# A change to a kernel

A Trainium2 kernel in raw Bass. Each change is traced through the code before it is run; then its result is given, and at the end why.

## The inputs

From the reference program:

~~~python
D_MODEL = 1024
BATCH = 1
SEQ = 256
DEPTH = 2
N_MIXERS = 2
N_HGRN_LAYERS = (DEPTH + 1) // 2
N_DSA_LAYERS = DEPTH // 2
HGRN_EXPAND = 128
HGRN_HEADS = D_MODEL // HGRN_EXPAND
HGRN_DK = HGRN_EXPAND
HGRN_DV = D_MODEL // HGRN_HEADS
HGRN_CHUNK = 32
ATT_HEADS = 16
ATT_HEAD_DIM = D_MODEL // ATT_HEADS
ATT_KV_HEADS = 2
ATT_GROUP = ATT_HEADS // ATT_KV_HEADS
IDX_HEADS = 8
IDX_HEAD_DIM = 64
TOPK_MAX = 256
Q_BLOCK = 128
DSA_SPLITS = (ATT_HEADS * ATT_HEAD_DIM, ATT_KV_HEADS * ATT_HEAD_DIM, ATT_KV_HEADS * ATT_HEAD_DIM,
              IDX_HEADS * IDX_HEAD_DIM, IDX_HEAD_DIM, IDX_HEADS)
DSA_IN_WIDTH = sum(DSA_SPLITS)
REL_BUCKETS = 32
REL_MAX_DIST = 128
D_FF = 2816
CONV_WIDTH = 3
EPS = 1e-6
NEG_BIG = -1e30
TINY = 1e-30
N_EVEN = (DEPTH + 1) // 2
N_ODD = DEPTH // 2
N_NORMS = 6
D_FF_2 = ((8 * D_MODEL // 3 + 127) // 128) * 128
FFN_RES = 0.5
SB_HEADS = 8
SB_HEAD_DIM = 64
SB_WIDTH = SB_HEADS * SB_HEAD_DIM
SB_BLOCK = 128
CONV_CH = D_MODEL // 2
def setup_inputs(seed=0):
    out = dict(first_inputs(seed))
    for name, value in second_inputs(seed + 1).items():
        if name != "x":
            out[name + "_2"] = value
    return out
def setup_inputs(seed=0):
    import zlib
    import numpy as np
    out = dict(_drawn_inputs(seed))
    spreads = {}
    factors = {'gla_b_gate_2': 8.0}
    for name, (base, spread) in spreads.items():
        noise = np.random.default_rng([zlib.crc32(name.encode()), seed]).standard_normal(out[name].shape)
        drawn = base * np.exp(spread * noise) if base else spread * noise
        out[name] = __import__('jax').numpy.asarray(drawn.astype(out[name].dtype))
    for name, factor in factors.items():
        out[name] = (out[name] * factor).astype(out[name].dtype)
    return out
~~~

## The kernel

This version passes the check below. Parts that the changes do not touch are left out, as marked.

~~~python
from contextlib import ExitStack
import math
import numpy as np
import concourse.bass as bass
from concourse import mybir
F32 = mybir.dt.float32
F32R = mybir.dt.float32r
BF16 = mybir.dt.bfloat16
U8 = mybir.dt.uint8
ALU = mybir.AluOpType
ACT = mybir.ActivationFunctionType
AX_X = mybir.AxisListType.X
P = 128
D = 1024
SEQ = 256
NTB = SEQ // P
NK = D // P
FF = 2816
SLAB = 256
NF = FF // SLAB
RING = 4
# ... lines 22 to 40 left out
LEVELS = [1, 2, 4, 8, 16, 32, 64]
DISTS = 3 * P
BIAS_ROWS = 16
WARM_HEADS = 3
EACH = [slice(c, c + 1, 1) for c in range(NK)]
# ... lines 46 to 51 stand in the diff
HGRN_PAIRS = ((0, 1), (2, 3), (0, 1), (2, 3))
GLA_PAIRS = ((3, 0), (1, 2), (3, 0))
NEXT_PIECES = (2, 2, 1, 2, 1)
HGRN_OUT, DSA_OUT, HYB_OUT, GLA_OUT = (2, 3, 0, 1), (0, 1, 2, 3), (0, 1, 2, 3), (1, 2, 3, 0)
FFN_SLOTS = [(2, 3, 0, 1), (0, 1, 2, 3), (2, 3, 0, 1), (0, 1, 2, 3), (2, 3, 0, 1), (1, 2, 3, 0)]
# ... lines 57 to 59 left out
def shape_constants():
    c = np.zeros((P, ZEROS), np.float32)
    i = np.arange(P)
    row, col = i[:, None], i[None, :]
    c[:, IDENT:IDENT + P] = np.eye(P)
    c[:, CAUSAL:CAUSAL + P] = np.where(col > row, NEG_BIG, 0.0)
    c[:, STRICT:STRICT + P] = np.where(row >= col, NEG_BIG, 0.0)
    c[:, TRI:TRI + P] = np.where(row >= col, -1.0, 0.0)
# ... lines 68 to 76 left out
    for n, m in enumerate(LEVELS):
        same = row // (2 * m) == col // (2 * m)
# ... lines 79 to 85 left out
    def __call__(self, sem, more=1):
        self.n[sem] = self.n.get(sem, 0) + more
        return self.n[sem]
class Uses:
# ... lines 90 to 92 left out
    def take(self, slot, dmas=1):
        u = self.uses[slot]
        self.uses[slot] += 1
        self.dmas[slot] += 16 * dmas
        return u, self.dmas[slot]
    def skip(self, slot, n):
        self.uses[slot] += n
        self.dmas[slot] += 16 * n
def build(nc, A, out):
    with ExitStack() as ctx:
        def sb(name, shape, dt=F32):
            return ctx.enter_context(nc.sbuf_tensor(name, shape, dt))
        def sem(name):
            return ctx.enter_context(nc.semaphore(name))
        raw = [sb(f"raw{s}", [P, 2048]) for s in range(RING)]
# ... lines 108 to 111 left out
        x_hi, x_lo = x_pair[:, :, 0, :], x_pair[:, :, 1, :]
# ... lines 113 to 120 left out
        ps = ctx.enter_context(nc.psum_tensor("ps", [P, 8, 512], F32))
# ... lines 122 to 141 left out
        def words(a, n):
            return arena[:, a:a + n]
# ... lines 144 to 182 left out
        def col(name, i=0):
            c = row_of[name] + i
            return cols[:, c:c + 1]
        raw_full = [sem(f"raw_full{s}") for s in range(RING)]
        hi_done = [sem(f"hi_done{s}") for s in range(RING)]
        slab_ready = [sem(f"slab_ready{s}") for s in range(RING)]
        slab_used = [sem(f"slab_used{s}") for s in range(RING)]
        x_in = [sem(f"x_in{tb}") for tb in range(NTB)]
        zeros_set, first_in, rows_in, tables_in = sem("zeros_set"), sem("first_in"), sem("rows_in"), sem("tables_in")
        rows_turned, cols_ready = sem("rows_turned"), sem("cols_ready")
# ... lines 193 to 199 left out
        xn_ready, turned, x_hi_done, x_ready = sem("xn_ready"), sem("turned"), sem("x_hi_done"), sem("x_ready")
        proj_free = [sem(f"proj_free{s}") for s in range(RING)]
# ... lines 202 to 221 left out
        ix_dots, ix_relu, ix_acc = sem("ix_dots"), sem("ix_relu"), sem("ix_acc")
        keys_zeroed = sem("keys_zeroed")
        at_mask, at_bias, at_qk, at_max, at_exp, at_tr, at_pt, at_pv = (
            sem("at_mask"), sem("at_bias"), sem("at_qk"), sem("at_max"), sem("at_exp"), sem("at_tr"), sem("at_pt"), sem("at_pv"))
        sb_z, sb_min, sb_ln, sb_sp, sb_rest, sb_w, sb_pv = (
# ... lines 227 to 233 stand in the diff
        def row_slab(w, r0):
            return w[bass.ds(r0, SLAB), :].rearrange("(c p) n -> p c n", p=P)
        def raw_cols(s, a=0, n=SLAB):
            return raw[s][:, :].rearrange("p (c n) -> p c n", c=NK)[:, :, a:a + n]
        def raw_rows(s):
            return raw[s][:, :].rearrange("p (c n) -> p c n", c=2)
        def wide_slab(w, c0, part):
            return w[part * 512:part * 512 + 512, bass.ds(c0, WIDE)].rearrange("(c p) n -> p c n", p=P)
        def raw_wide(s):
            return raw[s][:, :].rearrange("p (c n) -> p c n", c=HALF_K)
# ... lines 244 to 278 left out
        def hyb_views():
            return dict(
# ... lines 281 to 283 left out
                v=proj[:, 8:10, :], pad=words(5120, 4 * (SEQ + CONV_TAPS - 1)).rearrange("p (c t) -> p c t", c=4),
                co=words(6400, 1024).rearrange("p (c t) -> p c t", t=SEQ), cs=words(7424, 1024).rearrange("p (c t) -> p c t", t=SEQ),
                l=words(8448, 1536).rearrange("p (b n) -> p b n", b=4),
                sp=words(9984, 1536).rearrange("p (b n) -> p b n", b=4), w=words(11520, 1536).rearrange("p (b n) -> p b n", b=4))
        def sums_before(f):
            return f * (NF - 2) - min(f, 2)
# ... lines 290 to 295 stand in the diff
        def block_chunks(x, tb, g):
            return x[:, g, tb * P:tb * P + P]
        def v_of(la, tb, hd, dv):
            c = hd * dv
            return la["v"][:, c // SLAB, tb * SLAB + c % SLAB:tb * SLAB + c % SLAB + dv]
        @block.sync
        def _(sp):
            ring = Uses()
            def load(slot, pieces):
                u, _ = ring.take(slot, len(pieces))
                sp.wait_ge(slab_ready[slot], u + 1)
                for dst, src in pieces:
                    sp.dma_start(dst, src).then_inc(raw_full[slot], 16)
            def load_four_columns(w, c0, n):
                with sp.Fori(0, n) as i:
                    for s in range(RING):
                        sp.wait_ge(slab_ready[s], i + (ring.uses[s] + 1))
                        sp.dma_start(raw_cols(s), col_slab(w, i * (RING * SLAB) + (c0 + s * SLAB))).then_inc(raw_full[s], 16)
                for s in range(RING):
                    ring.skip(s, n)
            def load_four_wide(w, c0, n):
                with sp.Fori(0, n) as i:
                    for s in range(RING):
                        sp.wait_ge(slab_ready[s], i + (ring.uses[s] + 1))
                        sp.dma_start(raw_wide(s), wide_slab(w, i * (RING * SLAB) + (c0 + s // 2 * WIDE), s % 2))\
                            .then_inc(raw_full[s], 16)
# ... lines 322 to 329 left out
            def fetch_bias(piece):
                p0 = piece * BIAS_ROWS
                skewed = bass.AP(bias_dram.tensor, P - 1 - p0, [[DISTS - 1, BIAS_ROWS], [BIAS_ROWS * DISTS, ATT_HEADS], [1, SEQ]])
                sp.dma_start(bias_x[p0:p0 + BIAS_ROWS, :, :], skewed).then_inc(bias_in, 16)
            def load_ffn_and_bias(f):
# ... lines 335 to 341 left out
                for i in range(2, NF):
# ... lines 343 to 345 left out
                    if i == 2:
                        sp.wait_ge(bias_out, 16)
                        sp.wait_ge(h_ready, 2)
# ... lines 349 to 351 left out
            def load_ffn(f):
# ... lines 353 to 359 left out
                with sp.Fori(0, NF - 2) as i:
                    sp.wait_ge(slab_ready[c], i + (ring.uses[c] + 1))
                    sp.dma_start(raw_cols(c), col_slab(up, i * SLAB + 2 * SLAB)).then_inc(raw_full[c], 16)
                    sp.wait_ge(slab_ready[d], i + (ring.uses[d] + 1))
                    sp.dma_start(raw_cols(d), col_slab(up, i * SLAB + (FF + 2 * SLAB))).then_inc(raw_full[d], 16)
                    sp.wait_ge(slab_ready[a], i + (ring.uses[a] + 1))
                    sp.dma_start(raw_rows(a), row_slab(down, i * SLAB + SLAB)).then_inc(raw_full[a], 16)
                for s in (a, c, d):
                    ring.skip(s, NF - 2)
                load(b, [(raw_rows(b), row_slab(down, (NF - 1) * SLAB))])
            for tb in range(NTB):
                sp.dma_start(h[:, tb, :], A["x"][0, tb * P:tb * P + P, :]).then_inc(x_in[tb], 16)
            for s in range(RING):
                load(s, [(raw_cols(s), col_slab(hgrn_in, D + s * SLAB))])
            for p0, t, k, src in row_src[1:]:
                sp.dma_start(rows[p0:p0 + k, t, :], src).then_inc(rows_in, 16)
# ... lines 376 to 381 stand in the diff
            load_ffn_and_bias(0)
            ki = dsa_in[:, DSA_KI:DSA_KI + 64].rearrange("(c p) n -> p c n", p=P)
            load(0, [(raw_cols(0, 0, IDX_HEADS), col_slab(dsa_in, DSA_W, IDX_HEADS)),
                     (raw_cols(0, IDX_HEADS, P), col_slab(dsa_in, DSA_V, P))])
            load(1, [(raw_cols(1, 0, 64), ki), (raw_cols(1, 64, 64), ki)])
# ... lines 387 to 409 left out
            for tb in range(NTB):
                sp.wait_ge(h_ready, 2 * 11 - 1 + tb)
                sp.dma_start(out[0, tb * P:tb * P + P, :], h[:, tb, :]).then_inc(stored, 16)
            sp.wait_ge(stored, 16 * NTB)
        @block.gpsimd
        def _(pool):
            ring = Uses()
            def low(slot, u):
                pool.wait_ge(hi_done[slot], u + 1)
                pool.tensor_tensor(w_lo[slot][:, :], raw[slot][:, :], w_hi[slot][:, :].bitcast(F32), ALU.subtract)\
                    .then_inc(slab_ready[slot], 1)
            def low_one(slot):
                u, _ = ring.take(slot)
                low(slot, u)
            def low_four(n):
                with pool.Fori(0, n) as i:
                    for s in range(RING):
                        low(s, i + ring.uses[s])
                for s in range(RING):
                    ring.skip(s, n)
            def ffn_elsewhere(f):
                a, b, c, d = FFN_SLOTS[f]
                ring.skip(a, NF)
                ring.skip(b, 2)
                ring.skip(c, NF - 1)
# ... lines 435 to 444 stand in the diff
            low_four(1)
            for s in range(RING - 1):
                low_one(s)
            ring.skip(3, 1)
            ffn_elsewhere(0)
            for s, n in enumerate((3, 2, 2, 2)):
                ring.skip(s, n)
# ... lines 452 to 468 left out
            for s, n in ((0, 3), (1, 3), (2, 1), (3, 4)):
                ring.skip(s, n)
# ... lines 471 to 474 left out
        def _(act):
            ring, want = Uses(), Tally()
            made = [0] * RING
# ... lines 478 to 480 left out
            def high(slot, u, full):
                act.wait_ge(raw_full[slot], full)
                act.wait_ge(slab_used[slot], u + 1)
                act.activation(w_hi[slot][:, :], raw[slot][:, :], ACT.Copy).then_inc(hi_done[slot], 1)
            def high_one(slot, dmas=1):
                high(slot, *ring.take(slot, dmas))
            def high_part(slot, part):
                if part == 0:
                    u, full = ring.take(slot)
                    act.wait_ge(raw_full[slot], full)
                    act.wait_ge(slab_used[slot], u + 1)
# ... lines 492 to 501 left out
            def all_copied():
                for s in range(RING):
                    act.wait_ge(proj_free[s], made[s] + 1)
            def evacuate(s, dst, scale=1.0, func=ACT.Copy, bank=None):
                act.wait_ge(slab_used[s], ring.uses[s] + 1)
                ins = act.activation(dst, ps[:, 4 + s if bank is None else bank, :], func, scale=scale).then_inc(proj_free[s], 1)
                made[s] += 1
                return ins
            def evacuate_pair(pair, dst, func=ACT.Copy, banks=None):
                act.wait_ge(slab_used[pair[1]], ring.uses[pair[1]] + 1)
                for tb, s in enumerate(pair):
                    src = ps[:, 4 + s if banks is None else banks[tb], :].rearrange("p (j c) -> p j c", j=2)
                    act.activation(dst[:, :, tb * SLAB:tb * SLAB + SLAB], src, func).then_inc(proj_free[s], 1)
# ... lines 515 to 540 left out
            def product_half(tb, last, half, part):
# ... lines 542 to 545 left out
                else:
                    act.wait_ge(slab_used[last], ring.uses[last] + 1)
# ... lines 548 to 552 left out
            def split_block(tb, groups, gains, base=4, at={}):
                before = want(turned, NK // 2) - NK // 2
                for g, gain in zip(groups, gains):
                    if g.start in at:
                        at[g.start]()
                    act.wait_ge(turned, before + (g.stop + 1) // 2)
# ... lines 559 to 566 stand in the diff
                act.wait_ge(tok_done, f + 1)
                act.activation(ff_tok[:, 0, :], ps[:, 0, :], ACT.Copy).then_inc(tok_copied, 1)
                preload(ACT.Silu)
                if f == 2:
                    high_one(c_)
                high_one(d)
                act.wait_ge(slab_used[b_], ring.uses[b_] + 1)
                act.activation(ff_tok[:, 1, :], ps[:, 2, :], ACT.Copy).then_inc(tok_copied, 1)
                a0, c0, d0 = ring.uses[a], ring.uses[c_] - 1, ring.uses[d] - 1
                ma, mc, md = ring.dmas[a], ring.dmas[c_] - 16, ring.dmas[d] - 16
                def up_done(b, i):
# ... lines 578 to 581 left out
                    else:
                        act.wait_ge(slab_used[d], i + (d0 + 1))
                def start_gate(b, i, odd):
# ... lines 585 to 587 left out
                    if conv:
                        for g in range(2):
                            c = i * 2 + (row_of["ffn_conv_w"] + f_conv * 132 + 88 + g * 22 + b)
                            cb = i * 2 + (row_of["ffn_conv_b"] + f_conv * 44 + g * 22 + b)
                            ins = act.activation(ff_c[:, b, g, :], bank[:, g * SEQ:g * SEQ + SEQ], ACT.Identity,
                                                 bias=cols[:, bass.ds(cb, 1)], scale=cols[:, bass.ds(c, 1)])
# ... lines 594 to 599 left out
                def first_taps(g, i):
                    for b in range(2):
# ... lines 602 to 604 left out
                        act.activation(ff_c[:, b, g, :], ff_u[:, b, g, :], ACT.Identity, bias=cols[:, bass.ds(cb, 1)],
                                       scale=cols[:, bass.ds(c, 1)]).then_inc(first_tap[g][b], 1)
# ... lines 607 to 619 left out
                def split(b, i, last):
                    act.wait_ge(gt_done[b], i + (q0 + 2))
                    if b == 0:
                        if last:
                            act.wait_ge(slab_used[d], i + (d0 + 1))
                        else:
                            act.wait_ge(slab_used[a], i + (a0 + 1))
                    dst = x_hi if last else g_hi
                    act.activation(dst[:, b, :], ff_g[:, b, :], ACT.Copy).then_inc(gt_hi[b], 1)
# ... lines 629 to 661 left out
                ring.skip(a, NF - 1)
                ring.skip(c_, NF - 2)
                ring.skip(d, NF - 2)
                high_one(b_)
                if f < len(FFNS) - 1:
                    high_one(c_, NEXT_PIECES[f])
# ... lines 668 to 674 left out
                if f < len(FFNS) - 1:
                    high_one(d, NEXT_PIECES[f])
# ... lines 677 to 680 left out
            act.wait_ge(eps_set, 1)
            preload(ACT.Sqrt)
            for tb in range(NTB):
                square_first(tb)
            def columns(a, z, times):
# ... lines 686 to 695 stand in the diff
                high_one(s)
            def linear_attention(H, values, gates, groups, gains):
                for pair, j in values:
                    high_one(pair[0])
                    evacuate_pair(pair, la["v"][:, j:j + 2, :])
                    high_one(pair[1])
                gate = la["gate"].rearrange("p (s n) -> p s n", n=512)
                for pair, j in gates:
                    high_one(pair[0])
                    evacuate_pair(pair, gate[:, j:j + 2, :], ACT.Silu)
                    high_one(pair[1])
                preload(ACT.Sqrt)
                for tb in range(NTB):
# ... lines 709 to 712 left out
                    act.activation(head_std[:, tb * H:tb * H + H], head_ssq[:, tb * H:tb * H + H], ACT.Sqrt, scale=H / D,
                                   bias=eps_col).then_inc(la_std, 1)
                for tb in range(NTB):
                    split_block(tb, groups, gains)
            la = hgrn_views()
# ... lines 718 to 726 stand in the diff
            act.wait_ge(bias_vec_done, 1)
            link(act.activation(bias_vec[0:ATT_HEADS, :], ps[0:ATT_HEADS, 2, 0:DISTS], ACT.Copy, scale=-1.0))
            act.dma_start(bias_dram, bias_vec[0:ATT_HEADS, :].unsqueeze(1).broadcast_to([ATT_HEADS, BIAS_ROWS, DISTS]))\
                .then_inc(bias_out, 16)
            high_four(1)
            for s in range(RING):
                made[s] += 2
            two = list(zip(HGRN_PAIRS, (0, 2)))
            linear_attention(HG_HEADS, two, two, PAIRS, [col("hgrn_gate_norm")] * 4)
            def fetch_gain(src):
                act.dma_start(gain_row, src.unsqueeze(0).broadcast_to([P, D])).then_inc(gain_in, 16)
            def normed_ffn(f, norm, updates, conv=False, f_conv=0, after_out=True, last=None, half=False, gain=None, first=True):
# ... lines 739 to 742 left out
                if after_out and first:
                    high_one(a, 2)
                    high_one(b_, 2)
# ... lines 746 to 789 left out
            act.wait_ge(slab_used[0], ring.uses[0] + 1)
            for j in range(2):
                half = slice(64 * j, 64 * j + 64)
                ins = act.activation(dsa["k"][half, :, j, :], ps[half, 4, :].rearrange("p (g t) -> p g t", t=SEQ), ACT.Copy,
                                     scale=-64 ** -0.5)
            ins.then_inc(proj_free[0], 1)
# ... lines 796 to 822 left out
            for l in range(2):
# ... lines 824 to 837 left out
                if l == 0:
# ... lines 839 to 883 left out
                    for b in range(2):
                        act.activation(x_hi[:, 2 * b:2 * b + 2, :], ps[:, 4 + b, :].rearrange("p (c t) -> p c t", t=SEQ), ACT.Copy)\
                            .then_inc(x_hi_done, 1)
# ... lines 887 to 891 left out
                    def conv_high(c):
                        act.wait_ge(cv_silu, c + 1)
                        act.activation(x_hi[:, 4 + c, :], hyb["cs"][:, c, :], ACT.Copy).then_inc(x_hi_done, 1)
                    for c in range(4):
                        act.wait_ge(cv_back, c // 2 + 1)
                        act.activation(hyb["cs"][:, c, :], ps[:, 6 + c // 2, c % 2 * SEQ:c % 2 * SEQ + SEQ], ACT.Silu,
                                       bias=col("conv_ln_b_2", c), scale=col("conv_ln_g_2", c)).then_inc(cv_silu, 1)
# ... lines 899 to 904 left out
                else:
# ... lines 906 to 924 left out
                    act.activation(la["f"], la["x"], ACT.Exp, scale=1.0 / GLA_TAU).then_inc(gate_decay, 1)
# ... lines 926 to 940 left out
        def _(dve):
            used, made, want, lows = [0] * RING, [0] * RING, Tally(), Uses()
            def all_copied():
                for s in range(RING):
                    dve.wait_ge(proj_free[s], made[s] + 1)
# ... lines 946 to 950 left out
            def copy_product(s, at, parts=(P, 512), scale=1.0, bank=None):
                used[s] += 1
                made[s] += 1
                dve.wait_ge(slab_used[s], used[s] + 1)
                dst, src = arena[0:parts[0], at:at + parts[1]], ps[0:parts[0], 4 + s if bank is None else bank, 0:parts[1]]
                dve.tensor_scalar(dst, src, scale, None, ALU.mult).then_inc(proj_free[s], 1)
# ... lines 957 to 959 left out
            def copy_four(n, at):
                with dve.Fori(0, n) as i:
                    for s in range(RING):
                        dve.wait_ge(slab_used[s], i + (used[s] + 2))
                        dve.tensor_copy(arena[:, bass.ds(i * 2048 + (at + s * 512), 512)], ps[:, 4 + s, :]).then_inc(proj_free[s], 1)
                for s in range(RING):
                    used[s] += n
                    made[s] += n
# ... lines 968 to 970 left out
            def inverse_rms(tb):
                one = slice(tb, tb + 1)
# ... lines 973 to 975 left out
            def split_block(tb, groups, gains, base=4, at={}):
                for g, gain in zip(groups, gains):
                    if g.start in at:
                        at[g.start]()
                    if g.start % 2 == 0:
                        dve.wait_ge(x_hi_done, want(x_hi_done, 2 // (g.stop - g.start)))
                    dve.scalar_tensor_tensor(block_chunks(x_lo, tb, g), turned_chunks(tb, g, base), gain,
# ... lines 983 to 990 stand in the diff
                r = inverse_rms(tb)
                for half in range(2):
                    at = slice(half * 512, half * 512 + 512)
                    dve.tensor_scalar(xn[:, tb, at], h[:, tb, at], r, None, ALU.mult).then_inc(xn_ready, 1)
            def product_done(tb, last):
                if tb == 0:
                    dve.wait_ge(half_done, want(half_done))
                else:
                    dve.wait_ge(slab_used[last], used[last] + 1)
            def add_half(tb, last, half):
                at = slice(half * 512, half * 512 + 512)
# ... lines 1002 to 1009 left out
            def gain_half(tb, last, eps, half):
# ... lines 1011 to 1017 left out
                dve.tensor_tensor(xn[:, tb, at], flat(2 * tb + half), gain_row[:, at], ALU.mult).then_inc(y_gained, 1)
# ... lines 1019 to 1044 left out
            def low_one(slot):
                u, _ = lows.take(slot)
                dve.wait_ge(hi_done[slot], u + 1)
                dve.tensor_tensor(w_lo[slot][:, :], raw[slot][:, :], w_hi[slot][:, :].bitcast(F32), ALU.subtract)\
                    .then_inc(slab_ready[slot], 1)
            def low_part(slot, part):
# ... lines 1051 to 1055 left out
                if part == 1:
                    ins.then_inc(slab_ready[slot], 1)
            def lows_elsewhere(n):
                for s in range(RING):
                    lows.skip(s, n[s])
# ... lines 1061 to 1106 left out
            def ffn(conv, f_conv, f):
# ... lines 1108 to 1112 left out
                def low(slot, u):
                    dve.wait_ge(hi_done[slot], u)
                    dve.tensor_tensor(w_lo[slot][:, :], raw[slot][:, :], w_hi[slot][:, :].bitcast(F32), ALU.subtract)\
                        .then_inc(slab_ready[slot], 1)
                def gated(i, b, up):
# ... lines 1118 to 1120 left out
                    dve.tensor_tensor(ff_g[:, b, :], ff_s[:, b, :], up, ALU.mult).then_inc(gt_done[b], 1)
# ... lines 1122 to 1127 left out
                def sum_parts(i, g, b):
                    if g == 0 and b == 0:
                        dve.wait_ge(gate_half, i + (s0 - 1))
                    elif g == 0:
                        dve.wait_ge(slab_used[c_], i + (used[c_] + 1))
                    elif b == 0:
                        dve.wait_ge(up_half, i + f * (NF - 1))
                    else:
                        dve.wait_ge(slab_used[d], i + (used[d] + 1))
# ... lines 1137 to 1225 left out
            def linear_attention(la, H, dv, groups, gains, value_lows, elsewhere, low_after):
# ... lines 1227 to 1248 left out
                def next_level(n, g):
# ... lines 1250 to 1267 left out
                    dve.tensor_tensor(k_lo, k_lo, by_up, ALU.mult).then_inc(la_factors, 1)
                    if n < len(LEVELS) - 1:
                        dve.tensor_tensor(decay(n + 1, g), lower, upper, ALU.mult).then_inc(la_decay, 1)
                for g in range(2):
                    dve.tensor_tensor(group(qt, g), group(q, g), group(f, g), ALU.mult).then_inc(la_factors, 1)
# ... lines 1273 to 1275 left out
                for n in range(H // 2):
                    dve.wait_ge(la_scores, want(la_scores))
                    dve.tensor_tensor(by_head(scores, n), by_head(flat(n), 0),
                                      ident.unsqueeze(1).broadcast_to([P, 4, P]), ALU.mult).then_inc(la_masked, 1)
# ... lines 1280 to 1291 left out
                for tb in range(NTB):
# ... lines 1293 to 1301 left out
                    else:
                        split_block(0, groups, gains)
                    for hd in range(H):
                        c = hd * dv
                        ins = dve.scalar_tensor_tensor(
                            xn[:, tb, c:c + dv], ps[:, 2 * tb + c // 512, c % 512:c % 512 + dv], head_rstd[:, a + hd:a + hd + 1],
                            gate[:, c // SLAB, tb * SLAB + c % SLAB:tb * SLAB + c % SLAB + dv], ALU.mult, ALU.mult)
                        if hd % (H // 2) == H // 2 - 1:
                            ins.then_inc(xn_ready, 1)
                split_block(1, groups, gains)
            def low_of_banks(n):
                for b in range(n):
                    dve.wait_ge(x_hi_done, want(x_hi_done))
                    dve.tensor_tensor(x_lo[:, 2 * b:2 * b + 2, :], ps[:, 4 + b, :].rearrange("p (c t) -> p c t", t=SEQ),
                                      x_hi[:, 2 * b:2 * b + 2, :].bitcast(F32), ALU.subtract)\
                        .then_inc(x_ready, 1)
            for s in range(RING):
                dve.sem_inc(slab_ready[s], 1)
                dve.sem_inc(slab_used[s], 1)
                dve.sem_inc(proj_free[s], 1)
            for b in range(2):
                dve.sem_inc(gt_done[b], 1)
                for g in range(2):
                    dve.sem_inc(part_sum[g][b], 1)
            dve.wait_ge(first_in, 2 * 16)
# ... lines 1327 to 1336 stand in the diff
            lb_col = cols[:, row_of["hgrn_lower_bounds"]:row_of["hgrn_lower_bounds"] + NK]
            dve.tensor_tensor(lb_a, lb_col, lb_col, ALU.subtract).then_inc(lb_step, 1)
            dve.wait_ge(lb_step, 2)
            link(dve.reciprocal(lb_a, lb_b))
            link(dve.tensor_tensor(lb_b, lb_b, lb_a, ALU.mult))
            link(dve.tensor_tensor(lb, lb_b, lb_b, ALU.subtract))
            link(dve.tensor_scalar(one_minus_lb, lb, -1.0, 1.0, ALU.mult, ALU.add))
            la = hgrn_views()
            for s in range(RING):
                used[s] += 1
                made[s] += 1
            all_copied()
            for hd in range(HG_HEADS):
                f = la["f"][:, hd * SEQ:hd * SEQ + SEQ]
                ins = dve.tensor_scalar(f, f, one_minus_lb[:, hd:hd + 1], lb[:, hd:hd + 1], ALU.mult, ALU.add)
            link(ins)
            link(dve.tensor_scalar(la["f"], la["f"], TINY, None, ALU.max))
            for hd in range(HG_HEADS):
                k = la["k"][:, hd * SEQ:hd * SEQ + SEQ]
                ins = dve.tensor_scalar(k, k, one_minus_lb[:, hd:hd + 1], None, ALU.mult)
# ... lines 1357 to 1375 left out
            dve.wait_ge(slab_used[0], used[0] + 1)
            weights_values = ps[:, 0, 0:NTB * (IDX_HEADS + P)].rearrange("p (b n) -> p b n", b=NTB)
            dve.tensor_copy(dsa["w"].rearrange("p (b n) -> p b n", b=NTB), weights_values[:, :, 0:IDX_HEADS])
            dve.tensor_copy(dsa["v"], weights_values[:, :, IDX_HEADS:IDX_HEADS + P]).then_inc(proj_free[0], 1)
# ... lines 1380 to 1392 left out
            for tb in range(NTB):
                S = (tb + 1) * P
                score = dsa["score"][:, tb, 0:S]
                for hd in range(IDX_HEADS):
# ... lines 1397 to 1400 left out
                    if hd == 0:
                        dve.tensor_scalar(score, r, w, None, ALU.mult).then_inc(ix_acc, 1)
                    else:
                        dve.wait_ge(ix_acc, tb * IDX_HEADS + hd)
                        dve.scalar_tensor_tensor(score, r, w, score, ALU.mult, ALU.add).then_inc(ix_acc, 1)
            low_one(0)
            dve.wait_ge(ix_acc, NTB * IDX_HEADS)
            for tb in range(NTB):
# ... lines 1409 to 1420 left out
                dve.tensor_tensor(diag, diag, const[:, CAUSAL:CAUSAL + P], ALU.subtract).then_inc(at_mask, 1)
# ... lines 1422 to 1440 left out
            def normalise(tb):
# ... lines 1442 to 1445 left out
                for half in range(2):
                    inv = dsa["att_inv"][:, a + 8 * half:a + 8 * half + 8].unsqueeze(2).broadcast_to([P, 8, 64])
                    dve.tensor_tensor(xn[:, tb, half * 512:half * 512 + 512].rearrange("p (h d) -> p h d", d=64),
                                      flat(4 + half).rearrange("p (h d) -> p h d", d=64), inv, ALU.mult).then_inc(xn_ready, 1)
# ... lines 1450 to 1477 left out
            for l in range(2):
                ffn(False, 0, 2 + 2 * l)
                after_ffn(2 + 2 * l, ("norm_g_2", l * 6 + 2), True, 2 if l == 0 else None)
                if l == 0:
# ... lines 1482 to 1485 left out
                    def gated_half(half, u_slot, gate_slot):
# ... lines 1487 to 1489 left out
                        dve.wait_ge(slab_used[u_slot], used[u_slot] + 1)
                        dve.wait_ge(proj_free[gate_slot], made[gate_slot] + 1)
                        dve.tensor_tensor(hyb["pad"][:, 2 * half:2 * half + 2, pad:pad + SEQ],
                                          ps[:, 4, :].rearrange("p (c t) -> p c t", t=SEQ), hyb["gate"][:, half, :, :], ALU.mult)\
                            .then_inc(proj_free[u_slot], 1)
                        dve.wait_ge(proj_free[u_slot], made[u_slot] + 1)
                    last_tap = {}
                    taps = [(k, 2 * half + c) for half in range(2) for k in range(CONV_TAPS) for c in range(2)]
                    def convolve(n):
                        for _ in range(n):
# ... lines 1500 to 1505 left out
                            if k == 0:
                                dve.tensor_scalar(dst, src, w, col("conv_dw_b_2", c), ALU.mult, ALU.add).then_inc(cv_tap, 1)
                            else:
                                dve.wait_ge(cv_tap, before)
                                dve.scalar_tensor_tensor(dst, src, w, dst, ALU.mult, ALU.add).then_inc(cv_tap, 1)
# ... lines 1511 to 1520 left out
                        dve.tensor_tensor(hyb["sp"][:, hd % 4, :], ps[:, hd % 4, 0:3 * P], hyb["l"][:, hd % 4, :], ALU.max)\
# ... lines 1522 to 1578 left out
                    for tb in range(NTB):
                        dve.tensor_scalar(xn[:, tb, 0:512], ps[:, 6 + tb, :], ln_mv[:, 2 * tb:2 * tb + 1], ln_rstd[:, tb:tb + 1],
                                          ALU.subtract, ALU.mult).then_inc(cv_norm, 1)
                    for c in range(4):
                        dve.wait_ge(x_hi_done, want(x_hi_done))
                        dve.tensor_tensor(x_lo[:, 4 + c, :], hyb["cs"][:, c, :], x_hi[:, 4 + c, :].bitcast(F32), ALU.subtract)\
                            .then_inc(x_ready, 1)
                    low_one(FFN_SLOTS[3][0])
                    low_one(FFN_SLOTS[3][1])
                else:
# ... lines 1589 to 1595 left out
                    dve.wait_ge(slab_used[2], used[2] + 1)
# ... lines 1597 to 1627 left out
        def _(pe):
            used, made, want = [0] * RING, [0] * RING, Tally()
# ... lines 1630 to 1644 left out
            def tokens(s, bank, a, n, at, blocks=range(NTB), fresh=None, before_end=None):
                for tb in blocks:
                    for k in range(NK):
                        if before_end is not None and k == NK - 2:
                            before_end()
                        if fresh is not None:
                            pe.wait_ge(x_ready, fresh + k + 1)
# ... lines 1652 to 1654 left out
            def feature_slab(s, fresh=None):
                features(s, 4 + s, 0, P, 0, fresh)
                return features(s, 4 + s, P, P, SEQ)
            def project_four(how, n, fresh=None):
                with pe.Fori(0, n) as i:
                    for s in range(RING):
                        pe.wait_ge(slab_ready[s], i + (used[s] + 2))
                        pe.wait_ge(proj_free[s], i + (made[s] + 1))
                        (how(s) if s or fresh is None else how(s, fresh)).then_inc(slab_used[s], 1)
                for s in range(RING):
                    used[s] += n
                    made[s] += n
            def begin(s):
                pe.wait_ge(slab_ready[s], used[s] + 2)
                pe.wait_ge(proj_free[s], made[s] + 1)
                used[s] += 1
                made[s] += 1
            def project(how, s):
                begin(s)
                how(s).then_inc(slab_used[s], 1)
            def tokens_wide(s, bank, tb, part, fresh=None, turn_at=None):
                for kk in range(HALF_K):
                    k = part * HALF_K + kk
                    if fresh is not None:
                        pe.wait_ge(x_ready, fresh + k + 1)
# ... lines 1680 to 1683 left out
            def token_part(pair, part, tb, fresh=None, banks=None, turn_at=None):
                s = pair[part]
                if tb == 0:
                    pe.wait_ge(slab_ready[s], used[s] + 2)
                    if part == 0:
                        for q in pair:
                            pe.wait_ge(proj_free[q], made[q] + 1)
# ... lines 1691 to 1693 left out
                if tb == NTB - 1:
                    ins.then_inc(slab_used[s], 1)
            def all_copied():
                for s in range(RING):
                    pe.wait_ge(proj_free[s], made[s] + 1)
            def x_new(n=NK):
                return want(x_ready, n) - n
            def x_split(n=NK):
                pe.wait_ge(x_ready, want(x_ready, n))
            def keep_warm(n, bank=7):
                z = zeros.bitcast(BF16)
                for _ in range(n):
                    pe.matmul(ps[:, bank, :], z[:, 0:P], z[:, 0:512], start=True, stop=True, skip_group_check=True)
            def turn_block(tb, base=4):
                for c in range(NK):
                    if c % 4 == 0:
                        pe.wait_ge(xn_ready, want(xn_ready))
                    at = tb * SEQ + c % 2 * P
                    ins = pe.transpose(ps[:, base + c // 2, at:at + P], xn[:, tb, c * P:c * P + P], ident)
                    if c % 2 == 1:
                        ins.then_inc(turned, 1)
            def project_out(slots, need, at={}, ks=range(NK)):
                for tb in range(NTB):
                    for k in ks:
# ... lines 1718 to 1720 left out
                        if tb == 0 and kk == 0:
                            pe.wait_ge(slab_ready[s], used[s] + 2)
                        pe.wait_ge(x_ready, need(tb, k))
# ... lines 1724 to 1730 left out
                        if tb == NTB - 1 and kk == 1:
                            ins.then_inc(slab_used[s], 1)
                for s in slots[ks.start // 2:ks.stop // 2]:
                    used[s] += 1
            def turn_after(tb, split):
                pe.wait_ge(x_ready, split)
# ... lines 1737 to 1743 left out
            def ffn(f, late=False, before_end=lambda: None):
                a, b_, c_, d = FFN_SLOTS[f]
                q0, s0, conv = f * NF, sums_before(f), f < 2
                x0, x1 = x_new(), x_new()
# ... lines 1748 to 1755 left out
                def up_one(after_first):
                    pe.wait_ge(slab_ready[c_], used[c_] + 2)
# ... lines 1758 to 1761 left out
                    ins.then_inc(slab_used[c_], 1)
                    pe.wait_ge(slab_ready[d], used[d] + 2)
                    features(d, 6, 0, P, SEQ).then_inc(up_half, 1)
                    features(d, 7, P, P, SEQ).then_inc(slab_used[d], 1)
# ... lines 1766 to 1770 left out
                def low_sums(s, bank, a):
                    for k in range(NK):
                        at = k * SLAB + a
                        ins = pe.matmul(ps[:, bank, 0:SEQ], w_lo[s][:, at:at + P], x_hi[:, k, :], start=False, stop=k == NK - 1,
                                        skip_group_check=True)
                    return ins
                def up_in_place():
                    pe.wait_ge(slab_ready[c_], used[c_] + NF)
# ... lines 1779 to 1781 left out
                    ins.then_inc(slab_used[c_], 1)
                    pe.wait_ge(slab_ready[d], used[d] + NF)
                    features(d, 4, 0, P, SEQ).then_inc(up_half, 1)
                    features(d, 5, P, P, SEQ).then_inc(slab_used[d], 1)
                def up_sums(i, second=False):
                    for g, s in enumerate((c_, d)):
                        pe.wait_ge(slab_ready[s], i + (used[s] + 1))
# ... lines 1789 to 1794 left out
                        for b in range(2):
                            ins = low_sums(s, 4 + 2 * g + b, b * P)
                            ins.then_inc(((gate_half, slab_used[c_]), (up_half, slab_used[d]))[g][b], 1)
# ... lines 1798 to 1802 left out
                def down(i, first=False):
                    pe.wait_ge(slab_ready[a], i + (used[a] + 3))
# ... lines 1805 to 1809 left out
                    ins.then_inc(slab_used[a], 1)
                turn_at = NK - 1 if late else NK - 2
                pe.wait_ge(slab_ready[a], used[a] + 2)
                tokens_wide(a, 0, 0, 0, x0, turn_at)
                pe.wait_ge(slab_ready[b_], used[b_] + 2)
                tokens_wide(b_, 0, 0, 1, x0, turn_at).then_inc(tok_done, 1)
                tokens_wide(a, 2, 1, 0, x1).then_inc(slab_used[a], 1)
                turn_tokens(0)
                tokens_wide(b_, 2, 1, 1, x1).then_inc(slab_used[b_], 1)
# ... lines 1819 to 1829 left out
                pe.wait_ge(slab_ready[a], used[a] + (NF - 2 + 3))
                pe.wait_ge(g_ready, 2 * q0 + 2 * (NF - 2) + 2)
                pe.wait_ge(slab_ready[b_], used[b_] + 3)
                for tb in range(NTB):
# ... lines 1834 to 1836 left out
                    if tb == NTB - 1:
                        ins.then_inc(slab_used[a], 1)
# ... lines 1839 to 1846 left out
                    ins.then_inc(half_done if tb == 0 else slab_used[b_], 1)
# ... lines 1848 to 1851 left out
            def linear_attention(la, H, dv, rest, first):
# ... lines 1853 to 1862 left out
                for s in range(RING):
                    pe.wait_ge(proj_free[s], copied[s] + 1)
# ... lines 1865 to 1879 left out
                def outputs(tb, within):
                    for hd in range(H):
# ... lines 1882 to 1884 left out
                        if within:
                            ins = pe.matmul(o, la["scores"][:, n * P:n * P + P], v_of(la, tb, hd, dv),
                                            start=c % 512 == 0, stop=tb == 0,
                                            skip_group_check=True)
                        else:
                            ins = pe.matmul(o, la["cross"][:, hd * P:hd * P + P], v_of(la, 0, hd, dv), start=False, stop=True,
                                            skip_group_check=True)
                    return ins
                pe.wait_ge(proj_free[3], made[3] + 1)
                keep_warm(8)
                pe.wait_ge(la_masked, want(la_masked, H // 2 + 2 * len(LEVELS)))
                outputs(0, True).then_inc(la_out, 1)
                for s in range(H // 4):
                    pe.wait_ge(proj_free[CROSS_BANK[H] - 4 + s], made[CROSS_BANK[H] - 4 + s] + 1)
# ... lines 1899 to 1906 left out
                keep_warm(WARM_HEADS)
            def turn_rows(n):
                for t in range(-(-n // P)):
                    k = min(P, n - t * P)
                    ins = pe.transpose(ps[:, t // 4, t % 4 * P:t % 4 * P + k], rows[0:k, t, :], ident[0:k, 0:k])
                ins.then_inc(rows_turned, 1)
            pe.wait_ge(zeros_set, 1)
            pe.wait_ge(first_in, 2 * 16)
# ... lines 1915 to 1926 stand in the diff
            pe.wait_ge(tables_in, 3 * 16)
            pe.matmul(ps[0:ATT_HEADS, 2, 0:DISTS], rel_bias_sb[0:BUCKETS, :], const[0:BUCKETS, ONEHOT:ONEHOT + DISTS],
                      start=True, stop=True).then_inc(bias_vec_done, 1)
            project_four(feature_slab, 1)
            la = hgrn_views()
            linear_attention(la, HG_HEADS, P, [(pair, part, tb) for pair in HGRN_PAIRS for part in range(2) for tb in range(NTB)], 2)
            project_out_turned(HGRN_OUT, PAIRS, 7)
            ffn(0, False, lambda: turn_block(0))
            x0, x1 = x_new(), x_new()
            begin(0)
            tokens(0, 0, 0, IDX_HEADS + P, 0, [0], x0)
            turn_block(1)
            tokens(0, 0, 0, IDX_HEADS + P, 0, [1], x1).then_inc(slab_used[0], 1)
            begin(1)
            features(1, 1, 0, P, 0).then_inc(slab_used[1], 1)
            for s in (2, 3):
                project(feature_slab, s)
# ... lines 1944 to 1960 left out
            for s in range(RING):
                pe.wait_ge(proj_free[s], copied[s] + 1)
# ... lines 1963 to 2020 left out
            for l in range(2):
                turn_block(0)
                if l == 0:
                    hyb = hyb_views()
                    x0, x1 = x_new(), x_new()
                    def slab_into(bank, s, fresh=None):
                        begin(s)
                        features(s, bank, 0, P, 0, fresh)
                        features(s, bank, P, P, SEQ).then_inc(slab_used[s], 1)
# ... lines 2030 to 2038 left out
                    def stick_logits(hd):
# ... lines 2040 to 2046 left out
                        for c0 in (0, SEQ):
                            ins = pe.matmul(bank[:, c0:c0 + P], ident, const[:, STRICT:STRICT + P], start=False, stop=False,
                                            skip_group_check=True)
# ... lines 2050 to 2083 left out
                    for s in range(2):
                        pe.wait_ge(proj_free[s], made[s] + 1)
# ... lines 2086 to 2113 left out
                else:
                    la = gla_views()
                    x0, x1 = x_new(), x_new()
# ... lines 2117 to 2120 left out
                    pe.wait_ge(slab_ready[2], used[2] + 2)
                    features(2, 2, 0, GATE_RANK, 0).then_inc(slab_used[2], 1)
# ... lines 2123 to 2158 left out
~~~

## The check

Each version is built for the chip and then run in the instruction-level simulator with its race detector on. The run must end, and the outputs must be finite and agree with the reference within bounds. A version can fail by a data race, a semaphore race, a deadlock, NaN or inf, wrong values, a read of memory that it has not written, or a refusal by the build. The simulator fills memory that was never written with NaN and refuses most reads of bytes that still belong to an earlier tile. The race detector takes semaphore waits and drains, with what follows from them, as order. Queue order serves between TensorE's matmuls and transposes, except in the row-tile case below; on another engine it does not order a compute instruction's write after an earlier compute instruction's read, whatever the distance. It also counts as data races, when nothing orders them, two engines on one PSUM bank and 32-partition quadrant, reads included; two matmuls from different row tiles of one tiling mode into one bank and quadrant; and two Pool instructions in which different Q7 cores both read or both write the same 16 partitions, the cores being counted from each operand's start partition. A wait on an engine's compute instruction covers its earlier compute instructions. Most reads of SBUF or PSUM bytes last written under another tensor's name are refused, padding included.

## Change 1, to the kernel above

~~~diff
--- before.py
+++ after.py
@@ -46,6 +46,7 @@
 PAIRS = [slice(c, c + 2, 1) for c in range(0, NK, 2)]
 HYB_IN = ((2, 6), (3, 8), (2, 0), (3, 2), (0, 7), (1, 9), (2, 1), (3, 3))
 GLA_REST = (0, 1, 2, 3)
+FIRST_BANK = 2
 CROSS_BANK = {HG_HEADS: 4, GLA_HEADS: 5}
 WIDE = 2 * SLAB
 HALF_K = NK // 2
@@ -227,7 +228,7 @@
             sem("sb_z"), sem("sb_min"), sem("sb_ln"), sem("sb_sp"), sem("sb_rest"), sem("sb_w"), sem("sb_pv"))
         cv_tap, cv_turn, cv_ms, cv_std, cv_norm, cv_back, cv_silu = (
             sem("cv_tap"), sem("cv_turn"), sem("cv_ms"), sem("cv_std"), sem("cv_norm"), sem("cv_back"), sem("cv_silu"))
-        stored = sem("stored")
+        stored, x_whole = sem("stored"), sem("x_whole")
         block = ctx.enter_context(nc.Block())
         def col_slab(w, c0, n=SLAB):
             return w[:, bass.ds(c0, n)].rearrange("(c p) n -> p c n", p=P)
@@ -290,6 +291,11 @@
         def halves(t, m):
             v = t.rearrange("p (n two m) -> p n two m", two=2, m=m)
             return v[:, :, 0, :], v[:, :, 1, :]
+        first_x = words(8192, NK * SEQ).rearrange("p (k t) -> p k t", t=SEQ)
+        def by_block(t):
+            return t.rearrange("p (b t) -> p b t", t=P)
+        def turned_chunk(k):
+            return ps[:, 4 + k // 2, :].rearrange("p (b c t) -> p c b t", b=NTB, t=P)[:, k % 2, :, :]
         def turned_chunks(tb, g, base=4):
             a = tb * 2 + g.start % 2
             return ps[:, base + g.start // 2, :].rearrange("p (c t) -> p c t", t=P)[:, a:a + g.stop - g.start, :]
@@ -376,6 +382,8 @@
             sp.dma_start(const[:, CAUSAL:ZEROS], A["shape_const"][:, CAUSAL:ZEROS]).then_inc(tables_in, 16)
             sp.dma_start(masks_in, A["level_masks"]).then_inc(tables_in, 16)
             sp.dma_start(rel_bias_sb[0:BUCKETS, :], A["rel_bias"]).then_inc(tables_in, 16)
+            sp.wait_ge(slab_used[0], 2)
+            sp.sem_inc(slab_ready[0], 1)
             load_four_columns(hgrn_in, 0, 1)
             load_four_wide(hgrn_in, 2 * D, 2)
             load_out(hgrn_out, HGRN_OUT, range(RING))
@@ -435,10 +443,8 @@
                 ring.skip(d, NF - 1)
             pool.memset(eps_col, EPS).then_inc(eps_set, 1)
             pool.memset(zeros, 0.0).then_inc(zeros_set, 1)
-            low_one(0)
-            ring.skip(1, 1)
-            low_one(2)
-            low_one(3)
+            for s in range(1, RING):
+                ring.skip(s, 1)
             low_four(1)
             for s in range(RING):
                 ring.skip(s, 1)
@@ -559,8 +565,9 @@
                     act.activation(block_chunks(x_hi, tb, g), turned_chunks(tb, g, base), ACT.Copy, scale=gain).then_inc(x_hi_done, 1)
             def split_normed(tb, name, i, at={}):
                 split_block(tb, EACH, [col(name, i * NK + c) for c in range(NK)], 4, at)
-            def split_first(tb):
-                split_block(tb, EACH, [col("attn_norm", c) for c in range(NK)], 4 - 4 * tb)
+            def split_first(k):
+                act.wait_ge(turned, NK // 2 + k // 2 + 1)
+                act.activation(by_block(x_hi[:, k, :]), turned_chunk(k), ACT.Copy, scale=col("attn_norm", k)).then_inc(x_hi_done, 1)
             def ffn(conv, f_conv, f):
                 a, b_, c_, d = FFN_SLOTS[f]
                 q0, h0, s0, t0 = f * NF, f * (NF - 1), sums_before(f), f_conv * (NF - 3)
@@ -686,10 +693,11 @@
                 act.wait_ge(rows_turned, times)
                 act.activation(cols[:, a:z], ps[:, 0:2, :].rearrange("p b n -> p (b n)")[:, a:z], ACT.Copy).then_inc(cols_ready, 1)
             columns(0, n_first, 1)
-            high_one(0)
+            ring.take(0)
             act.wait_ge(cols_ready, 1)
-            for tb in range(NTB):
-                split_first(tb)
+            want(turned, NK)
+            for k in range(NK):
+                split_first(k)
             high_one(1)
             preload(ACT.Sigmoid)
             for s in range(2, RING):
@@ -718,9 +726,9 @@
             for s in range(RING):
                 high_one(s)
                 act.wait_ge(slab_used[s], ring.uses[s])
-                at = slice(s * 512, s * 512 + 512)
-                act.activation(la["k"][:, at], ps[:, 4 + s, :], ACT.Sigmoid, scale=-1.0)
-                act.activation(la["f"][:, at], ps[:, 4 + s, :], ACT.Sigmoid).then_inc(proj_free[s], 1)
+                at, bank = slice(s * 512, s * 512 + 512), 4 + s if s else FIRST_BANK
+                act.activation(la["k"][:, at], ps[:, bank, :], ACT.Sigmoid, scale=-1.0)
+                act.activation(la["f"][:, at], ps[:, bank, :], ACT.Sigmoid).then_inc(proj_free[s], 1)
             columns(n_first, n_rows, 2)
             act.wait_ge(lb_step, 1)
             act.activation(lb_b, lb_a, ACT.Exp).then_inc(lb_step, 1)
@@ -983,8 +991,14 @@
                                              block_chunks(x_hi, tb, g).bitcast(F32), ALU.mult, ALU.subtract).then_inc(x_ready, 1)
             def split_normed(tb, name, i, at={}):
                 split_block(tb, EACH, [col(name, i * NK + c) for c in range(NK)], 4, at)
-            def split_first(tb):
-                split_block(tb, EACH, [col("attn_norm", c) for c in range(NK)], 4 - 4 * tb)
+            def whole_first(k):
+                dve.wait_ge(turned, NK // 2 + k // 2 + 1)
+                dve.tensor_scalar(by_block(first_x[:, k, :]), turned_chunk(k), col("attn_norm", k), None, ALU.mult)\
+                    .then_inc(x_whole, 1)
+            def split_first(k):
+                dve.wait_ge(x_hi_done, want(x_hi_done))
+                dve.scalar_tensor_tensor(by_block(x_lo[:, k, :]), turned_chunk(k), col("attn_norm", k),
+                                         by_block(x_hi[:, k, :]).bitcast(F32), ALU.mult, ALU.subtract).then_inc(x_ready, 1)
             def scaled_block(tb, between=lambda: None):
                 add_eps(tb, EPS)
                 between()
@@ -1327,10 +1341,13 @@
             for tb in range(NTB):
                 scaled_block(tb)
             dve.wait_ge(cols_ready, 1)
-            for tb in range(NTB):
-                split_first(tb)
-            low_one(1)
-            lows_elsewhere([2, 1, 2, 2])
+            for k in range(NK):
+                whole_first(k)
+            for k in range(NK):
+                split_first(k)
+            for s in range(1, RING):
+                low_one(s)
+            lows_elsewhere([1, 1, 1, 1])
             dve.wait_ge(tables_in, 3 * 16)
             dve.wait_ge(cols_ready, 2)
             link(dve.tensor_copy(level_mask[:, :, :], masks_in))
@@ -1915,12 +1932,21 @@
             turn_rows(n_first)
             keep_warm(3)
             turn_block(0)
-            pe.wait_ge(cols_ready, 1)
-            turn_block(1, 0)
-            x0, x1 = x_new(), x_new()
-            pe.wait_ge(x_ready, x0 + 2)
-            keep_warm(9, 4)
-            project_four(feature_slab, 1, x1)
+            turn_block(1)
+            pe.wait_ge(raw_full[0], 16)
+            used[0] += 1
+            made[0] += 1
+            for b in range(2):
+                for k in range(NK):
+                    pe.wait_ge(x_whole, k + 1)
+                    at = k * SLAB + b * P
+                    ins = pe.matmul(ps[:, FIRST_BANK, b * SEQ:b * SEQ + SEQ], raw[0][:, at:at + P], first_x[:, k, :],
+                                    start=k == 0, stop=k == NK - 1, skip_group_check=True)
+            ins.then_inc(slab_used[0], 1)
+            x_split()
+            for s in range(1, RING):
+                project(feature_slab, s)
+            pe.wait_ge(proj_free[0], made[0] + 1)
             pe.wait_ge(rows_in, 16 * (len(row_src) - 1))
             pe.wait_ge(cols_ready, 1)
             turn_rows(n_rows)
~~~

### Trace

1. The diff, hunk by hunk.
- `FIRST_BANK = 2`, a PSUM bank; new semaphore `x_whole`.
- New views: `first_x` (arena words 8192 to 10240), `by_block`, `turned_chunk(k)` in bank `4 + k // 2`.
- SP: a wait on `slab_used[0] >= 2`, then `sp.sem_inc(slab_ready[0], 1)`.
- Pool: the first `low_one` calls go; slots 1 to 3 are skipped once.
- ACT `split_first(k)`: one copy per chunk, both token blocks, waiting on `turned`.
- ACT: `high_one(0)` becomes `ring.take(0)`; `want(turned, NK)`; eight `split_first`.
- ACT: the sigmoids of slot 0 read bank 2.
- DVE: new `whole_first(k)` (reads `turned_chunk`, writes `first_x`, raises `x_whole`) and `split_first(k)`.
- DVE: both loops, `low_one` for slots 1 to 3, `lows_elsewhere([1, 1, 1, 1])`.
- PE: `turn_block(1)` into banks 4 to 7, 16 fp32 matmuls from `raw[0]` and `first_x` into bank 2, three `project` calls, a wait on `proj_free[0]`.

2. Layout. `turn_block` writes chunk c of block tb to `ps[:, base + c // 2, at:at + P]` with `at = tb * SEQ + c % 2 * P`. For c = 3, tb = 1: bank 5, columns 384 to 512. `turned_chunk(3)` splits bank 5 as b, c, t with sizes 2, 2, 128 and takes c = 1: columns 128 to 256 and 384 to 512. These match; the operand is [128, 2, 128], as is `by_block(...)` of a 256-wide chunk.

3. `turned` values. Each `turn_block` increments at odd c, four times. Block 0 gives 1 to 4, block 1 gives 5 to 8. The wait `NK // 2 + k // 2 + 1` is 5 for k = 0 and 1, 6 for k = 2 and 3, 8 for k = 7. Value 5 comes from the transpose c = 1 of block 1, the last write into bank 4; later transposes go to banks 5 to 7. So PE against each reader is ordered per bank. `want(turned, NK)` adds 8, the same as two old `split_block` calls of 4.

4. ACT against DVE on banks 4 to 7. Are the two engines kept off one bank? ACT reaches `split_first(0)` after `act.wait_ge(cols_ready, 1)`, waits `turned >= 5`, and reads `turned_chunk(0)`, bank 4, all 128 partitions. DVE reaches `whole_first(0)` after `dve.wait_ge(cols_ready, 1)`, waits `turned >= 5`, and reads the same `turned_chunk(0)`. `whole_first` holds no wait on `x_hi_done`. ACT's `split_first` holds no wait on `x_whole` or any DVE semaphore. The wait on `cols_ready` 1 orders DVE after ACT's `columns` copy only, which precedes ACT's bank 4 reads. ACT's earlier waits (`eps_set`, `rows_turned`, those inside `square_first`, whose lines are left out) can only concern DVE work before `whole_first`: `turned` itself follows `xn_ready` from `scaled_block`, and `whole_first` raises only `x_whole`, which the diff gives to PE alone. The Trainium skill, "PSUM — Partial Sum Buffer", states that two engines on one bank and quadrant collide, a ScalarE read against a VectorE read included, and the check counts that pair as a data race. Both reads are released by the same increment, `turned` = 5. The same unordered pair repeats on banks 5, 6 and 7 at values 6, 7 and 8. This is a data race on bank 4, unordered on every schedule.

5. DVE `split_first(k)` against ACT. The wait is `want(x_hi_done)`, one more per trip: 1 for k = 0, 2 for k = 1, 8 for k = 7. For k = 0 DVE reads bank 4 after ACT's chunk 0, while ACT's chunk 1 also reads bank 4. The old code waited at even `g.start` for two increments, `2 // (g.stop - g.start)`, covering both reads of the bank. The new wait covers one. So every even k leaves a second unordered pair; odd k is closed by the wait. This comes after step 4 in DVE's queue.

6. The `x_hi_done` and `x_ready` totals. The old code raised each 16 times here, the new code 8. DVE's tally takes 8 from `want(x_hi_done)`. PE's `x_split()` takes `want(x_ready, NK)` = 8 in place of two `x_new()`. Both tallies fall with the increments, so later waits stay reachable.

7. `hi_done[0]`. ACT's `ring.take(0)` advances `uses[0]` to 1 without raising `hi_done[0]`. ACT's next `high_one(0)` has u = 1, waits `slab_used[0] >= 2` and `raw_full[0] >= 32`, and brings `hi_done[0]` to 1. Pool no longer takes slot 0 (`range(1, RING)`), so `low_four(1)` runs `low(0, 0)` and waits `hi_done[0] >= 1`: met. DVE's `lows` went to [2, 2, 2, 2] before; now `low_one` gives [0, 1, 1, 1] plus [1, 1, 1, 1] = [1, 2, 2, 2]. Slot 0 is one lower on both consumers, in step with the missing increment.

8. `slab_ready[0]`. DVE's opening `sem_inc` gives 1. The first low of slot 0 is gone; SP supplies value 2 after `slab_used[0] >= 2`. That value is DVE's 1 plus the last of the 16 matmuls; the Trainium skill, "TensorE: Matmul & The Clock Gate", states that matmuls complete in program order. SP's reload of `raw[0]` in `load_four_columns` waits `slab_ready[0] >= 2` and so follows PE's reads. The next increment (Pool, value 3) needs that reload, so no other increment can meet the wait. PE then waits `used[0] + 2` = 3. No cycle: `x_whole` depends only on `turned` and `cols_ready`.

9. Bank 2. Group b = 0 fills columns 0 to 256 with `start` at k = 0 and ends at k = 7 before b = 1 starts; the second `start` clears bits only, and the finished sum stays. ACT reads bank 2 after `slab_used[0] >= ring.uses[0]` = 2. The bias matmul into `ps[0:ATT_HEADS, 2, ...]` follows `pe.wait_ge(proj_free[0], made[0] + 1)` = 2, raised by the second sigmoid. That wait closes the reuse.

10. Banks 5 to 7 under `project` for slots 1 to 3. `x_split()` waits `x_ready >= 8`, DVE's last read, which followed `x_hi_done >= 8` and all `whole_first` instructions. All readers are done. The removed `pe.wait_ge(cols_ready, 1)` guarded bank 0, which `turn_block(1)` no longer writes; the wait before `turn_rows(n_rows)` remains.

11. `first_x`. DVE writes chunk k before PE's `x_whole >= k + 1`. Whether words 8192 to 10240 overlap `la["k"]`, `la["f"]` or another live view is decided by lines left out. The sigmoid writes follow `slab_used[0] >= 2`, after PE's last read of `first_x`. Operands: `raw` is F32 in SBUF, each output is 256 columns in one bank, each DVE instruction has one PSUM input. The arena's dtype is not printed.

12. Ranking. Counts, bank 2 and the `raw[0]` reload close. Two faults remain, both ACT and DVE reads of one bank. The first met is `whole_first(0)` against ACT's `split_first(0)` on bank 4, released together at `turned` = 5 with nothing between them; step 5 follows later. The forecast is a data race on PSUM bank 4.

Verdict before the run: it fails with a data race (chance of passing: 4 in 100).

### Result

The version failed with a data race.

~~~text
PsumBankConflict: PSUM bank conflict (core 0): Activation READ(ps) and the earlier DVE READ(ps) both use PSUM bank 4, partitions 0-31, and nothing orders them: the earlier instruction is DVE instruction #10 and engine Activation is only synchronized with DVE instructions through #7.
Prior Instruction I-2528 : DVE TensorScalarPtr wait:S[turned]>=5 out=[dt.float32@arena_set+8448:[[16384, 128], [1, 256]]] in=[dt.float32@ps_set+2176:[[4096, 128], [256, 2], [1, 128]], dt.float32@cols_set+1:[[640, 128], [1, 1]]] op0=AluOpType.mult reverse0=False op1=AluOpType.bypass reverse1=False apply_transpose=False is_tensor_scalar_addr=False is_scalar_tensor_tensor=False is_tensor_tensor_scan=False negate_second_output=False  update:S[x_whole]++1
Current Instruction I-649 : ACT Activation wait:S[turned]>=5 out=[dt.float32r@x_pair_set:[[4096, 128], [1, 256]]] in=[dt.float32@ps_set+2048:[[4096, 128], [256, 2], [1, 128]], 0, dt.float32@cols_set:[[640, 128], [1, 1]], 0] func=ActivationFunctionType.Copy  update:S[x_hi_done]++1
~~~

## Trying a fix

Step 4 found it: the message sets ACT's chunk 0 read (`ps_set+2048`) against `whole_first(1)` (`ps_set+2176`, DVE #10), both in bank 4. ACT needs `x_whole` past the bank's pair. Step 5 is the same slip reversed: DVE's `split_first` needs both of ACT's reads.

~~~diff
--- before.py
+++ after.py
@@ -568,4 +568,5 @@
             def split_first(k):
                 act.wait_ge(turned, NK // 2 + k // 2 + 1)
+                act.wait_ge(x_whole, k // 2 * 2 + 2)
                 act.activation(by_block(x_hi[:, k, :]), turned_chunk(k), ACT.Copy, scale=col("attn_norm", k)).then_inc(x_hi_done, 1)
             def ffn(conv, f_conv, f):
@@ -997,5 +998,6 @@
                     .then_inc(x_whole, 1)
             def split_first(k):
-                dve.wait_ge(x_hi_done, want(x_hi_done))
+                if k % 2 == 0:
+                    dve.wait_ge(x_hi_done, want(x_hi_done, 2))
                 dve.scalar_tensor_tensor(by_block(x_lo[:, k, :]), turned_chunk(k), col("attn_norm", k),
                                          by_block(x_hi[:, k, :]).bitcast(F32), ALU.mult, ALU.subtract).then_inc(x_ready, 1)
~~~

ACT enters each bank after `x_whole` 2, 4, 6 or 8; DVE returns after `x_hi_done` 2, 4, 6 or 8. Both tallies still end at 8. No cycle arises, because all `whole_first` calls precede DVE's first wait on ACT's splits. The remaining risk is a hidden fault: `first_x` overlapping a live view in lines left out, or the counts of slot 0, which steps 7 and 8 found in step. A pass is likely. Chance of passing: 85 in 100.

The patched version passed the check.

The run confirms that the two waits together pass the check, with the tallies of step 6 unchanged; the patched version was not run on a chip. The patch cures the fault: ACT enters a bank only after both `whole_first` reads, DVE returns only after both ACT reads. It gives up the overlap of the engines on one bank, which the hardware forbids anyway. The second hunk was not run alone, so it is not proven separately.

## Why change 1 failed

The rule is in the Trainium skill, "PSUM — Partial Sum Buffer": two engines may not touch one bank and quadrant unordered, read against read and disjoint columns included.

In the original kernel DVE's `split_block` waited `want(x_hi_done, 2 // (g.stop - g.start))` at even `g.start`, after both ACT reads of that bank and block.

A chip would be harmed where the reads overlap, likely since one increment releases both: the page reports status 1004 and mostly wrong data for colliding readers (not run here).

The trace in hindsight. The forecast was right, and step 4 decided it. One detail of step 12 differs from the report: it gives `whole_first(0)` as the first met, and the message names `whole_first(1)`. Both DVE reads of bank 4 are unordered against ACT's chunk 0 read. Step 4 leaned on the left-out waits of `square_first`; the message settles that doubt, ACT being synchronized through DVE #7 while the read is #10. It also shows the arena as float32, open in step 11. Whether words 8192 to 10240 overlap a live view still rests on left-out lines, but the patched version passed, so no such overlap fails the check. Step 5's fault follows from the code; no run shows it, since both waits were patched in together.

To carry over. When a change adds a second engine's access to PSUM behind the same producer semaphore, list per bank and quadrant which engines read or write it, and find what orders them. A wait on the producer orders each reader after TensorE, not the readers against each other, and different columns of one bank and quadrant do not help.
